# A change to a kernel

A Trainium2 kernel in raw Bass. Each change is traced through the code before it is run; then its result is given, and at the end why.

## The inputs

From the reference program:

~~~python
D_MODEL = 1024
BATCH = 1
SEQ = 1024
DEPTH = 1
HEAD_DIM = 64
N_ATTN_HEADS = 12
ATTN_WIDTH = N_ATTN_HEADS * HEAD_DIM
CONV_CHANNELS = D_MODEL // 4
MIX_WIDTH = ATTN_WIDTH + CONV_CHANNELS
IN_WIDTH = 3 * ATTN_WIDTH + 2 * CONV_CHANNELS
CONV_WIDTH = 31
DILATED_BRANCHES = ((128, 1), (512, 4), (2048, 16))
ATTN_BLOCK = 128
ROPE_THETA = 500000.0
ROPE_DIM = HEAD_DIM // 4
N_EXPERTS = 32
TOP_K = 4
D_FF = D_MODEL
SWIGLU_LIMIT = 7.0
SWIGLU_ALPHA = 1.702
MOE_BLOCK = 128
PLE_DIM = 256
NORM_EPS = 1e-6
kernel_name = "hymba_dilated_conformer_moe_ple_layer"
_drawn_inputs = setup_inputs
def setup_inputs(seed: int = 0) -> dict:
    key = jax.random.key(seed)
    ks = jax.random.split(key, 24)
    f32 = jnp.float32
    nrm = lambda k, shape, scale: jax.random.normal(k, shape, f32) * scale
    gain = lambda k, shape: 1.0 + 0.05 * jax.random.normal(k, shape, f32)
    x = jax.random.normal(ks[0], (BATCH, SEQ, D_MODEL), f32)
    p = jax.random.normal(ks[1], (DEPTH, BATCH, SEQ, PLE_DIM), f32)
    offsets = jax.random.randint(ks[2], (BATCH, 1), 0, 4096, dtype=jnp.int32)
    positions = offsets + jnp.arange(SEQ, dtype=jnp.int32)[None, :]
    return {
        "x": x,
        "p": p,
        "positions": positions,
        "g_mix_pre": gain(ks[3], (DEPTH, D_MODEL)),
        "w_in": nrm(ks[4], (DEPTH, D_MODEL, IN_WIDTH), D_MODEL ** -0.5),
        "w_dw": nrm(ks[5], (DEPTH, CONV_WIDTH, 1, CONV_CHANNELS), CONV_WIDTH ** -0.5),
        "b_dw": nrm(ks[6], (DEPTH, CONV_CHANNELS), 0.01),
        "g_conv_ln": gain(ks[7], (DEPTH, CONV_CHANNELS)),
        "b_conv_ln": nrm(ks[8], (DEPTH, CONV_CHANNELS), 0.01),
        "w_out": nrm(ks[9], (DEPTH, MIX_WIDTH, D_MODEL), MIX_WIDTH ** -0.5),
        "g_mix_post": gain(ks[10], (DEPTH, D_MODEL)),
        "g_ffn_pre": gain(ks[11], (DEPTH, D_MODEL)),
        "w_router": nrm(ks[12], (DEPTH, D_MODEL, N_EXPERTS), D_MODEL ** -0.5),
        "b_router": nrm(ks[13], (DEPTH, N_EXPERTS), 0.01),
        "w_gate_up": nrm(ks[14], (DEPTH, N_EXPERTS, D_MODEL, 2 * D_FF), D_MODEL ** -0.5),
        "b_gate_up": nrm(ks[15], (DEPTH, N_EXPERTS, 2 * D_FF), 0.01),
        "w_down": nrm(ks[16], (DEPTH, N_EXPERTS, D_FF, D_MODEL), D_FF ** -0.5),
        "b_down": nrm(ks[17], (DEPTH, N_EXPERTS, D_MODEL), 0.01),
        "g_ffn_post": gain(ks[18], (DEPTH, D_MODEL)),
        "w_ple": nrm(ks[19], (DEPTH, PLE_DIM, D_MODEL), PLE_DIM ** -0.5),
        "w_ple_gate": nrm(ks[20], (DEPTH, D_MODEL, D_MODEL), D_MODEL ** -0.5),
        "g_ple_post": gain(ks[21], (DEPTH, D_MODEL)),
    }
def setup_inputs(seed=0):
    import zlib
    import numpy as np
    out = dict(_drawn_inputs(seed))
    spreads = {}
    factors = {'b_gate_up': 8.0, 'b_down': 8.0}
    for name, (base, spread) in spreads.items():
        noise = np.random.default_rng([zlib.crc32(name.encode()), seed]).standard_normal(out[name].shape)
        drawn = base * np.exp(spread * noise) if base else spread * noise
        out[name] = __import__('jax').numpy.asarray(drawn.astype(out[name].dtype))
    for name, factor in factors.items():
        out[name] = (out[name] * factor).astype(out[name].dtype)
    return out
~~~

## The kernel

This version passes the check below. Parts that the changes do not touch are left out, as marked.

~~~python
from contextlib import ExitStack
import concourse.bass as bass
from concourse import mybir
P = 128
F32 = mybir.dt.float32
F32R = mybir.dt.float32r
I32 = mybir.dt.int32
U32 = mybir.dt.uint32
ALU = mybir.AluOpType
ACT = mybir.ActivationFunctionType
T = 1024
D = 1024
NT = T // P
KD = D // P
# ... lines 15 to 19 left out
TAPS = 31
TAPS_PER_PAIR = (TAPS - 1) // PAIRS
E = 32
TOPK = 4
DFF = 1024
PLE = 256
EPS = 1e-6
# ... lines 27 to 29 left out
TAIL = 32
GROUPS = P // TAIL
MAX_ITEMS = E + T * TOPK // (P + TAIL + 1)
MAX_BLOCKS = E + T * TOPK // P
# ... lines 34 to 44 left out
class Count:
    def __init__(self, start=0):
        self.start, self.n = start, 0
    def up(self, k=1):
        self.n += k
        return self.start + self.n
# ... lines 51 to 58 left out
def layer(nc, x, p_in, positions, g_mix_pre, w_in, w_dw, b_dw, g_conv_ln, b_conv_ln, w_out, g_mix_post,
# ... lines 60 to 62 left out
    with outer:
        stack = [outer]
        def sb(name, shape, dt=F32):
            return stack[-1].enter_context(nc.sbuf_tensor(name, shape, dt))
        def sem(name):
            return outer.enter_context(nc.semaphore(name))
        bank = outer.enter_context(nc.psum_tensor("bank", [P, 8, 512], F32))
        def banks(b, n=1):
            return bank[:, b:b + n, :].rearrange("p b c -> p (b c)")
        h1_dram = nc.dram_tensor("h1_scratch", (T, D), F32, kind="Internal").ap()
        u2_dram = nc.dram_tensor("u2_scratch", (T, D), F32, kind="Internal").ap()
        list_dram = nc.dram_tensor("token_list", (E * T + P, 1), I32, kind="Internal").ap()
        y_dram = nc.dram_tensor("expert_rows", (MAX_BLOCKS * P + P, D), F32, kind="Internal").ap()
# ... lines 76 to 78 left out
        ident = cst[:, 0:128]
# ... lines 80 to 84 left out
        ones = sb("ones", [P, P])
        row_of = sb("row_of", [P, NT, TOPK], I32)
        gate = sb("gate", [P, NT, TOPK])
        small = sb("small", [P, P * 8])
# ... lines 89 to 94 stand in the diff
        xall = sb("xall", [P, NT, D])
        mixT = xall
        uT = sb("uT", [P, KD, T])
# ... lines 98 to 100 left out
        wq = sb("wq", [P, KD, P])
        wk = sb("wk", [P, KD, P])
        qraw = sb("qraw", [P, T])
        rotc = sb("rotc", [P, T])
        qsw = sb("qsw", [P, T])
        qT = [sb(f"qT{i}", [P, T]) for i in range(2)]
        kT = [sb(f"kT{i}", [P, T]) for i in range(2)]
        S = [sb(f"S{i}", [P, T]) for i in range(4)]
        PT = sb("PT", [P, 2, 2, 512])
        mlog = sb("mlog", [P, T])
# ... lines 111 to 117 stand in the diff
        cvec = small[:, 400:406].rearrange("p (k c) -> p k c", k=3)
        wconv = raw[:, 0:2].rearrange("p a b c -> p (a b c)").rearrange("p (k n) -> p k n", k=KD)
        V = raw[:, 0:3].rearrange("p a b c -> p (a b c)").rearrange("p (t n) -> p t n", t=NT)
        wv = xall[:, 0:PAIRS].rearrange("p a b -> p (a b)").rearrange("p (k n) -> p k n", k=KD)
        bias_all = raw[:, 3:6].rearrange("p a b c -> p (a b c)")[0:E, 0:3 * D]
        bias_top = raw[:, 3:6].rearrange("p a b c -> p (a b c)")[0:E, 3 * D:6 * D]
# ... lines 124 to 176 left out
        ysb = sb("ysb", [P, D])
# ... lines 178 to 186 left out
        xt = sb("xt", [P, KD, TAIL])
        htail = sb("htail", [P, KD, TAIL])
# ... lines 189 to 192 left out
        gat_t = sb("gat_t", [P, 256])
        upc_t = sb("upc_t", [P, 256])
        sig_t = sb("sig_t", [P, 256])
        hid_t = sb("hid_t", [P, 256])
        ysb_t = sb("ysb_t", [P, 256])
        stack.pop()
        moe.close()
        fin = ExitStack()
        outer.enter_context(fin)
# ... lines 202 to 226 stand in the diff
        wc_in = sem("wc_in")
        tables_in = sem("tables_in")
# ... lines 229 to 235 stand in the diff
        xn_even = sem("xn_even")
# ... lines 237 to 243 stand in the diff
        conv_step = sem("conv_step")
        angle_step = sem("angle_step")
        trig_ready = sem("trig_ready")
# ... lines 247 to 253 stand in the diff
        qk_ready = sem("qk_ready")
        v_done = sem("v_done")
# ... lines 256 to 307 left out
        y_out = sem("y_out")
# ... lines 309 to 332 left out
        ytail_out = sem("ytail_out")
# ... lines 334 to 336 left out
        bias_out = sem("bias_out")
        bias_zero = sem("bias_zero")
# ... lines 339 to 358 stand in the diff
                    YROW: (MAX_BLOCKS - 1) * P}
        def read(eng, n, what):
            return eng.value_load(tab[0:1, bass.ds(n * 8 + what, 1)], min_val=0, max_val=ITEM_MAX[what])
        def hold(eng, s, value):
            eng.wait_ge(s, value)
            eng.sem_inc(tick, 1)
        A3 = 5
        N3 = 7
        R3 = 23
        M_AT, RANK_AT = 10, 14
# ... lines 369 to 375 stand in the diff
        def part(i):
            return 1 if i < 4 else 2
# ... lines 378 to 445 left out
        def gate_bank(q):
            return banks(2 + q % 2)
# ... lines 448 to 463 stand in the diff
            def turn_rows(n):
                pe.wait_ge(xg_in, 16 * n + 16)
                pe.wait_ge(xlo_ready, n)
                for k in range(KD):
                    mm = pe.transpose(banks(XT, 2)[:, k * P:k * P + P], xg[:, k * P:k * P + P], ident)
                mm.then_inc(xt4_done, 1)
            def turn_tail_rows(n, k1):
                hold(pe, xlo_ready, n)
# ... lines 472 to 566 left out
            def body(n, k1, tail):
                nk1 = k1 + tail
                for c in range(PIECES):
# ... lines 570 to 586 left out
                    if c == 7:
                        if tail:
                            hold(pe, ht_ready, 4 * k1 + 4)
                        with pe.If(nxt2 > 0):
                            hold(pe, xt_ready, nk1 + 1)
# ... lines 592 to 596 left out
            items.run(body)
# ... lines 598 to 663 stand in the diff
            dve.tensor_reduce(sel[:], ident.rearrange("p (j m) -> p m j", j=GROUPS), mybir.AxisListType.X,
# ... lines 665 to 713 left out
            def tail_rows(k1):
                dve.wait_ge(tail_free, PIECES * k1 + PIECES)
                dve.wait_ge(bias_d_in, 64 * k1 + 64)
                dve.wait_ge(ytail_out, 64 * k1)
# ... lines 718 to 765 left out
            items.run(body)
# ... lines 767 to 835 stand in the diff
            for t in range(NT):
# ... lines 837 to 842 left out
                    "(k p) n -> p k n", p=P)).then_inc(wk_in, 16)
# ... lines 844 to 850 stand in the diff
            load_q(0)
# ... lines 852 to 886 left out
            sp.dma_start(list_dram[0:E * T].rearrange("(p n) o -> p (n o)", p=P), zero_i).then_inc(list_zero, 16)
            for c in range(3, RAW):
                expert_piece(sp, 0, c, c)
            for t in range(NT):
# ... lines 891 to 896 left out
                sp.dma_start(h1_dram[t * P:t * P + P, :], h1[s][:]).then_inc(h1_out[s], 16)
# ... lines 898 to 910 left out
            def bias_rows(e, k):
                lo, hi = (0, 2 * DFF) if k == 0 else (2 * DFF, 3 * DFF)
                sp.dma_start(bsp[0:2, lo:hi].bitcast(F32),
                             bias_dram[bass.ds(e, 1), :, lo:hi].rearrange("e t n -> (e t) n")).then_inc(bias_in[k], 16)
# ... lines 915 to 946 left out
            all_pieces = sp.snap(read(sp, P - 1, BEFORE) * PIECES, min_val=0, max_val=MAX_ITEMS * PIECES)
# ... lines 948 to 983 stand in the diff
                pool.dma_start(cvec[:, k], col(v[0], 2), allow_slow_non_contiguous=True).then_inc(taps_in, 16)
# ... lines 985 to 988 left out
            for g in range(PAIRS):
                for m in range(2):
                    pool.wait_ge(raw_ready, group(g, 2 * m + 1) + 1)
                    pool.wait_ge(qk_ready, 2 * g + m)
                    pool.tensor_tensor(rotc[:], qraw[:], cosT[:], ALU.mult).then_inc(cos_part, 1)
            pool.wait_ge(qk_ready, 2 * PAIRS)
            pool.memset(zero_i, 0).then_inc(zero_set, 1)
            pool.wait_ge(list_zero, 16)
            with pool.Fori(0, NT) as t:
                hold(pool, pick3, R3 * t + R3)
                for k in range(TOPK):
                    pool.indirect_dma_start(out=list_dram, out_offset=bass.IndirectOffsetOnAxis(
                        ap=row_i[:, k:k + 1], axis=0), in_=tid_i[:], in_offset=None).then_inc(ids_out, 16)
            pool.wait_ge(ids_out, 16 * TOPK * NT)
# ... lines 1003 to 1009 left out
            def prepare(n):
                row = read(pool, n, ROW)
                pool.wait_ge(xt4_done, n)
                pool.dma_start(ids[:], list_dram[bass.ds(row, P), :]).then_inc(ids_in, 16)
                hold(pool, ids_in, 16 * n + 16)
                pool.indirect_dma_start(out=xg[:], out_offset=None, in_=u2_dram,
                                        in_offset=bass.IndirectOffsetOnAxis(ap=ids[:], axis=0)).then_inc(xg_in, 16)
                with pool.If(read(pool, n, TWO) > 0):
# ... lines 1018 to 1020 left out
                    pool.dma_start(ids_t[0:TAIL], list_dram[bass.ds(row + P, TAIL), :]).then_inc(ids_t_in, 16)
                    hold(pool, ids_t_in, 16 * k + 16)
                    pool.indirect_dma_start(out=xgt[0:TAIL], out_offset=None, in_=u2_dram,
                                            in_offset=bass.IndirectOffsetOnAxis(ap=ids_t[0:TAIL], axis=0)
# ... lines 1025 to 1029 left out
                    for j in range(GROUPS):
                        pool.dma_start(bias_d[j * TAIL:j * TAIL + TAIL],
                                       b_down[0, bass.ds(e, 1), j * 256:j * 256 + 256].rearrange("e n -> (e n)")
                                       .partition_broadcast(TAIL)).then_inc(bias_d_in, 16)
            prepare(0)
            with pool.Fori(0, 2) as o:
                with pool.If(read(pool, o * GROUP, LIVE) > 0):
# ... lines 1037 to 1045 stand in the diff
            pe.wait_ge(cst_in, 16)
            for t in range(NT):
# ... lines 1048 to 1050 left out
                for k in range(KD):
                    mm = pe.transpose(banks(2 * (t % 4), 2)[:, k * P:k * P + P], S[t % 4][:, k * P:k * P + P], ident)
# ... lines 1053 to 1087 left out
            def scores(s, c):
# ... lines 1089 to 1091 left out
                if i == 0 and c == 0:
                    pe.wait_ge(qk_ready, 2 * g + 2)
# ... lines 1094 to 1263 left out
            pe.matmul(banks(0)[:, 0:E], ones[:], Macc[:], start=True, stop=True).then_inc(cnt_done, 1)
            pe.wait_ge(e3, TWO_STEP)
            pe.matmul(banks(1)[:, 0:1], tri, item[:, TWO:TWO + 1], start=True, stop=True).then_inc(n2_done, 1)
            pe.transpose(banks(7)[:, 0:P], ident, ident).then_inc(stage3_end, 1)
# ... lines 1268 to 1272 left out
        def _(act):
            def square_x(t):
# ... lines 1275 to 1277 left out
                act.activation(PT[:, t % 2].rearrange("p h n -> p (h n)"), xall[:, t], ACT.Square,
                               accum_out=stat[:, t:t + 1]).then_inc(x_stat, 1)
            def scale_x(t):
                act.wait_ge(x_var, 2 * t + 2)
                act.activation(stat[:, 8 + t:9 + t], stat[:, 16 + t:17 + t], ACT.Sqrt).then_inc(x_rstd, 1)
                if t % 2 == 0:
# ... lines 1284 to 1286 left out
                    act.activation(S[t % 4][:], xall[:, t], ACT.Copy, scale=stat[:, 8 + t:9 + t]).then_inc(xn_even, 1)
# ... lines 1288 to 1292 left out
            for c in range(2):
                act.wait_ge(cproj_done, c + 1)
                act.activation(PT[:, c].rearrange("p h n -> p (h n)"), banks(4 * c + 2, 2), ACT.Sigmoid).then_inc(sig_ready, 1)
# ... lines 1296 to 1298 left out
            def qk_raw(pair, j, bank_no):
                act.wait_ge(proj_done, group(pair, j) + 1)
                act.wait_ge(qk_ready, 2 * pair + j // 2)
# ... lines 1302 to 1306 left out
            for t in range(NT):
                act.wait_ge(v_done, t + 1)
                act.activation(V[:, t], banks(4 + 2 * (t % 2), 2)[:, 0:AW], ACT.Copy).then_inc(v_ready, 1)
                if t == 3:
                    act.wait_ge(bias_raw_in, 48)
                    act.activation(bias_top.bitcast(F32R), bias_all, ACT.Copy).then_inc(bias_hi, 1)
            def exp(s):
                n = (s % NT + 1) * P
                for h in range(2):
                    b = 2 * (s % 2) + h
                    act.wait_ge(negmax, 2 * s + h + 1)
                    act.activation(S[b][:, 0:n], S[b][:, 0:n], ACT.Exp, bias=stat[:, 32 + b:33 + b],
                                   accum_out=stat[:, 36 + b:37 + b]).then_inc(exp_done, 1)
            def probs(s):
                i = s % NT
                n = width(i, 0)
                for h in range(2):
                    act.wait_ge(pt_done, 2 * chunk(s, 0) + h + 1)
                    act.activation(PT[:, 0, h, 0:n], banks(4 + h)[:, 0:n], ACT.Copy).then_inc(pt_act, 1)
            def mix(s):
                g, i = s // NT, s % NT
                act.wait_ge(pv_done, s + 1)
# ... lines 1329 to 1335 stand in the diff
            for s in range(LASTP):
                if s > 0:
# ... lines 1338 to 1345 left out
                if s == SQUARES:
                    act.wait_ge(ln_dve, 4)
                    for c in range(2):
                        act.activation(glu[:, c, 0:T], conv[:, c], ACT.Square).then_inc(ln_act, 1)
                if s == ROOT:
                    act.wait_ge(ln_dve, 7)
                    act.activation(glu[:, 1, 0:T], glu[:, 0, 0:T], ACT.Sqrt).then_inc(ln_act, 1)
                if s == GATES:
                    for c in range(2):
                        act.wait_ge(ln_dve, 9 + 2 * c)
                        act.activation(glu[:, c, 0:T], conv[:, c], ACT.Sigmoid).then_inc(ln_act, 1)
            def rows_in(t):
# ... lines 1358 to 1361 left out
                act.activation(h1[t % 2][:], banks(2, 2), ACT.Copy).then_inc(a3, 1)
                act.wait_ge(a3, A3 * t + 1)
                act.activation(junk3[:], h1[t % 2][:], ACT.Square, accum_out=st3[:, t % 2, 0:1]).then_inc(a3, 1)
            def root_mix(t):
                act.wait_ge(norm3, N3 * t + 2)
                act.activation(st3[:, t % 2, 2:3], st3[:, t % 2, 1:2], ACT.Sqrt).then_inc(a3, 1)
            def square_h(t):
                act.wait_ge(a3, A3 * t + 3)
                act.wait_ge(norm3, N3 * t + 4)
                act.activation(junk3[:], h1[t % 2][:], ACT.Square, accum_out=st3[:, t % 2, 3:4]).then_inc(a3, 1)
            def root_h(t):
                act.wait_ge(norm3, N3 * t + 6)
                act.activation(st3[:, t % 2, 5:6], st3[:, t % 2, 4:5], ACT.Sqrt).then_inc(a3, 1)
            def columns_u2(t, half):
                act.wait_ge(u2t_done, 2 * t + half + 1)
                act.activation(u2T[:, 4 * half:4 * half + 4].rearrange("p k n -> p (k n)"),
                               banks(4 + half if t == NT - 1 else 7), ACT.Copy).then_inc(u2t_ready, 1)
# ... lines 1379 to 1424 left out
            def hidden(n, j):
                act.wait_ge(ht_done, 4 * n + j + 1)
                act.activation(hhi[:, 2 * j:2 * j + 2].rearrange("p k n -> p (k n)"), banks(HT)[:, 0:256],
                               ACT.Copy).then_inc(hhi_ready, 1)
            def tail_sigmoid(k1, j):
                act.wait_ge(gat_t_ready, 4 * k1 + j + 1)
                act.activation(sig_t[0:TAIL], gat_t[0:TAIL], ACT.Sigmoid, scale=ALPHA).then_inc(sig_t_done, 1)
            def tail_hidden(k1, j):
                act.wait_ge(htt_done, 4 * k1 + j + 1)
                act.activation(htail[:, 2 * j:2 * j + 2].rearrange("p k n -> p (k n)"), banks(XT)[:, 0:2 * TAIL],
                               ACT.Copy).then_inc(ht_ready, 1)
            def rows_out(n, row):
                act.wait_ge(y_out, 16 * n)
                for d in range(2):
                    act.wait_ge(y_done, n + 1) if d == 0 else act.wait_ge(w_free, PIECES * n + PIECES)
                    act.activation(ysb[:, d * 512:d * 512 + 512], banks(d), ACT.Copy).then_inc(y_used[d], 1)
                act.wait_ge(y_used[1], n + 1)
                act.dma_start(y_dram[bass.ds(row, P), :], ysb[:]).then_inc(y_out, 16)
            def tail_rows_out(k1, row):
                act.wait_ge(ytail_ready, k1 + 1)
                for j in range(GROUPS):
                    act.dma_start(y_dram[bass.ds(row + P, TAIL), j * 256:j * 256 + 256],
                                  ysb_t[j * TAIL:j * TAIL + TAIL]).then_inc(ytail_out, 16)
# ... lines 1448 to 1456 left out
            def body(n, k1, tail):
                nk1 = k1 + tail
                for c in range(PIECES):
# ... lines 1460 to 1489 left out
                        tail_rows_out(k1, row)
                    if c == 11:
# ... lines 1492 to 1500 stand in the diff
            dve.wait_ge(cst_in, 16)
            dve.wait_ge(vec_in, 32)
            def stat_x(t):
                dve.wait_ge(x_stat, t + 1)
                dve.tensor_scalar(stat[:, 24 + t:25 + t], stat[:, t:t + 1], 1.0 / D, EPS, ALU.mult, ALU.add).then_inc(x_var, 1)
                dve.wait_ge(x_var, 2 * t + 1)
                dve.reciprocal(stat[:, 16 + t:17 + t], stat[:, 24 + t:25 + t]).then_inc(x_var, 1)
# ... lines 1508 to 1512 left out
            def columns_x(t):
                dve.wait_ge(xt_done, t + 1)
                dve.tensor_tensor(uT[:, :, t * P:t * P + P],
                                  banks(2 * (t % 4), 2).rearrange("p (k n) -> p k n", k=KD),
                                  gpre.unsqueeze(2).to_broadcast([P, KD, P]), ALU.mult).then_inc(ut_ready, 1)
# ... lines 1518 to 1527 left out
            dve.tensor_copy(posf[:], qT[0][:].bitcast(I32)).then_inc(angle_step, 1)
            dve.wait_ge(angle_step, a.up())
            dve.tensor_scalar(ang[:], posf[:], freq, None, ALU.mult).then_inc(angle_step, 1)
            dve.wait_ge(angle_step, a.up())
            for turn, dst in ((0.0, rs), (0.25, rc)):
                dve.tensor_scalar(kk[:], ang[:], 1.0 / TWO_PI, turn, ALU.mult, ALU.add).then_inc(angle_step, 1)
                dve.wait_ge(angle_step, a.up())
                dve.tensor_scalar(kk[:], kk[:], ROUND, ROUND, ALU.add, ALU.subtract).then_inc(angle_step, 1)
                dve.wait_ge(angle_step, a.up())
                dve.scalar_tensor_tensor(out=dst[:], in0=kk[:], scalar=-C1, in1=ang[:], op0=ALU.mult,
                                         op1=ALU.add).then_inc(angle_step, 1)
                dve.wait_ge(angle_step, a.up())
                dve.scalar_tensor_tensor(out=dst[:], in0=kk[:], scalar=-C2, in1=dst[:], op0=ALU.mult,
                                         op1=ALU.add).then_inc(angle_step, 1)
                dve.wait_ge(angle_step, a.up())
                dve.scalar_tensor_tensor(out=dst[:], in0=kk[:], scalar=-C3, in1=dst[:], op0=ALU.mult,
                                         op1=ALU.add).then_inc(angle_step, 1)
                dve.wait_ge(angle_step, a.up())
                dve.tensor_scalar(dst[:], dst[:], turn * TWO_PI, PI_IN, ALU.add, ALU.min).then_inc(angle_step, 1)
                dve.wait_ge(angle_step, a.up())
# ... lines 1548 to 1554 stand in the diff
                dve.tensor_tensor(glu[:, c, TAPS - 1:], banks(4 * c, 2), PT[:, c].rearrange("p h n -> p (h n)"),
                                  ALU.mult).then_inc(glu_ready, 1)
            for c in range(2):
                dve.wait_ge(glu_ready, c + 1)
                dve.tensor_scalar(conv[:, c], glu[:, c, TAPS - 1:], wdw[:, c, TAPS - 1:TAPS], cvec[:, 0, c:c + 1],
                                  ALU.mult, ALU.add).then_inc(conv_step, 1)
            def tap(j):
                for c in range(2):
                    dve.wait_ge(conv_step, 2 * j + c + 1)
                    dve.scalar_tensor_tensor(out=conv[:, c], in0=glu[:, c, j:j + T], scalar=wdw[:, c, j:j + 1],
                                             in1=conv[:, c], op0=ALU.mult, op1=ALU.add).then_inc(conv_step, 1)
            def rotate(g, m):
                dst = (qT, kT)[m][g % 2]
                dve.wait_ge(swap_in, 64 * (2 * g + m + 1))
                dve.tensor_tensor(dst[:], qsw[:], sinT[:], ALU.mult).then_inc(rot_step, 1)
                dve.wait_ge(rot_step, 2 * g + m + 1)
                dve.wait_ge(cos_part, 2 * g + m + 1)
                dve.tensor_tensor(dst[:], dst[:], rotc[:], ALU.add).then_inc(qk_ready, 1)
# ... lines 1573 to 1586 left out
            def mask(s, c):
# ... lines 1588 to 1592 left out
                for h in range(2):
# ... lines 1594 to 1600 left out
                    dve.tensor_tensor_reduce(out=S[b][:, c * 512:c * 512 + w], in0=score_bank(s, c, h)[:, 0:w],
                                             in1=mlog[:, T - n + c * 512:T - n + c * 512 + w], scale=1.0, scalar=NEG,
                                             op0=ALU.add, op1=ALU.max, accum_out=mx).then_inc(mask_done, 1)
# ... lines 1604 to 1676 left out
            def mix_var(t):
                st = st3[:, t % 2]
# ... lines 1679 to 1692 left out
            def h_var(t):
                st = st3[:, t % 2]
# ... lines 1695 to 1857 left out
    half = _ROPE_DIM // 2
# ... lines 1859 to 1890 left out
~~~

## The check

Each version is built for the chip and then run in the instruction-level simulator with its race detector on. The run must end, and the outputs must be finite and agree with the reference within bounds. A version can fail by a data race, a semaphore race, a deadlock, NaN or inf, wrong values, a read of memory that it has not written, or a refusal by the build. The simulator fills memory that was never written with NaN and refuses most reads of bytes that still belong to an earlier tile.

## Change 1, to the kernel above

~~~diff
--- before.py
+++ after.py
@@ -89,6 +89,7 @@
         tab = small[0:1, :].bitcast(I32)
         raw = sb("raw", [P, RAW, 4, 512])
         zeros = sb("zeros", [P, 256])
+        conv = sb("conv", [P, 2, T])
         pre = ExitStack()
         outer.enter_context(pre)
         stack.append(pre)
@@ -111,7 +112,6 @@
         cosT = sb("cosT", [P, T])
         sinT = sb("sinT", [P, T])
         glu = sb("glu", [P, 2, TAPS - 1 + T])
-        conv = sb("conv", [P, 2, T])
         stat = small[:, 2 * P:2 * P + 64]
         gpre = small[:, 320:320 + KD]
         wdw = small[:, 336:336 + 2 * TAPS].rearrange("p (c k) -> p c k", c=2)
@@ -202,25 +202,26 @@
         stack.append(fin)
         wpg = raw[:, 0:4].rearrange("p a b c -> p (a b c)").rearrange("p (k n) -> p k n", k=KD)
         wpl = raw[:, 4].rearrange("p b c -> p (b c)").rearrange("p (k n) -> p k n", k=2)
+        ptile = conv[:].rearrange("p c (t n) -> p (c t) n", n=PLE)
+        pl = sb("pl", [P, NT, D])
+        h2T = [sb(f"h2T{i}", [P, KD, P]) for i in range(2)]
+        pT = [sb(f"pT{i}", [P, 2, P]) for i in range(2)]
         yg = [sb(f"yg{i}", [P, TOPK, D]) for i in range(2)]
-        rsel = sb("rsel", [P, 2, TOPK], I32)
-        h2 = [sb(f"h2_{i}", [P, D]) for i in range(2)]
-        pt = [sb(f"pt{i}", [P, PLE]) for i in range(2)]
-        h2T = sb("h2T", [P, KD, P])
-        pT = sb("pT", [P, 2, P])
+        gfp = sb("gfp", [P, D])
+        gpp = sb("gpp", [P, D])
+        h2 = [sb(f"h2_{i}", [P, D]) for i in range(4)]
         sg5 = sb("sg5", [P, D])
         ffn = sb("ffn", [P, D])
         ple = sb("ple", [P, D])
         junk5 = sb("junk5", [P, D])
-        gfp = sb("gfp", [P, D])
-        gpp = sb("gpp", [P, D])
-        st5 = sb("st5", [P, 2, 8])
+        junk6 = sb("junk6", [P, D])
+        st5 = sb("st5", [P, NT, 8])
         stack.pop()
         fin.close()
         tick = sem("tick")
         cst_in = sem("cst_in")
         vec_in = sem("vec_in")
-        zeros_set = sem("zeros_set")
+        pool_set = sem("pool_set")
         rows_zero = sem("rows_zero")
         taps_in = sem("taps_in")
         x_in = [sem(f"x_in{i}") for i in range(4)]
@@ -229,7 +230,6 @@
         wq_in = sem("wq_in")
         wk_in = sem("wk_in")
         wv_in = sem("wv_in")
-        ones_set = sem("ones_set")
         x_stat = sem("x_stat")
         x_var = sem("x_var")
         x_rstd = sem("x_rstd")
@@ -237,7 +237,6 @@
         xn_odd = sem("xn_odd")
         xt_done = sem("xt_done")
         ut_ready = sem("ut_ready")
-        glu_pad = sem("glu_pad")
         cproj_done = sem("cproj_done")
         sig_ready = sem("sig_ready")
         glu_ready = sem("glu_ready")
@@ -247,7 +246,6 @@
         sign_set = sem("sign_set")
         proj_done = sem("proj_done")
         raw_ready = sem("raw_ready")
-        swap_zero = sem("swap_zero")
         swap_in = sem("swap_in")
         cos_part = sem("cos_part")
         rot_step = sem("rot_step")
@@ -339,20 +337,24 @@
         bias_in = [sem(f"bias_in{k}") for k in range(2)]
         bias_used = [sem(f"bias_used{k}") for k in range(2)]
         stage4_end = sem("stage4_end")
-        w5_in = sem("w5_in")
+        wpg_in = sem("wpg_in")
+        p5_in = sem("p5_in")
         gain5_in = sem("gain5_in")
-        rsel_set = sem("rsel_set")
+        tp_done = sem("tp_done")
+        pt_ready = sem("pt_ready")
+        pp_done = sem("pp_done")
+        pl_ready = sem("pl_ready")
         yg_in = [sem(f"yg_in{i}") for i in range(2)]
-        h5_in = [sem(f"h5_in{i}") for i in range(2)]
+        h5_in = [sem(f"h5_in{i}") for i in range(4)]
         ffn_dve = sem("ffn_dve")
         ffn_act = sem("ffn_act")
+        sg_done = sem("sg_done")
         ple_dve = sem("ple_dve")
         ple_act = sem("ple_act")
-        ple_read = sem("ple_read")
         t5_done = sem("t5_done")
         t5_ready = sem("t5_ready")
         g5_done = sem("g5_done")
-        out_dma = [sem(f"out_dma{i}") for i in range(2)]
+        out_dma = sem("out_dma")
         block = outer.enter_context(nc.Block())
         EXPERT, ROW, TWO, NTWO, LIVE, BEFORE, START, YROW = range(8)
         ITEM_MAX = {EXPERT: E - 1, ROW: E * T - P, TWO: 1, NTWO: MAX_ITEMS, LIVE: 1, BEFORE: MAX_ITEMS,
@@ -369,7 +371,7 @@
         LASTP = (PAIRS - 1) * NT
         OUT_K = ((0, 1, 2, 3), tuple(k for k in range(4, KD) if k != PAIRS - 1))
         F5 = 8
-        L5 = 4
+        L5 = 5
         TWO_STEP = 42
         TABLE_STEP = 48
         STEPS = PAIRS * NT
@@ -448,16 +450,13 @@
         XT, SUM, HT, ACC = 4, 5, 6, 7
         AHEAD = 4
         def pool_fin(pool):
-            def fetch5(i, s):
-                t = 2 * i + s
-                hold(pool, rsel_set, t + 1)
+            for t in range(NT):
+                if t >= 2:
+                    pool.wait_ge(ffn_dve, F5 * (t - 2) + TOPK)
                 for k in range(TOPK):
-                    pool.indirect_dma_start(out=yg[s][:, k], out_offset=None, in_=y_dram,
-                                            in_offset=bass.IndirectOffsetOnAxis(ap=rsel[:, s, k:k + 1], axis=0)
-                                            ).then_inc(yg_in[s], 16)
-            with pool.Fori(0, NT // 2) as i:
-                fetch5(i, 0)
-                fetch5(i, 1)
+                    pool.indirect_dma_start(out=yg[t % 2][:, k], out_offset=None, in_=y_dram,
+                                            in_offset=bass.IndirectOffsetOnAxis(ap=row_of[:, t, k:k + 1], axis=0)
+                                            ).then_inc(yg_in[t % 2], 16)
         def experts_pe(pe):
             pe.wait_ge(bias_zero, 2)
             pe.wait_ge(sel_set, 1)
@@ -598,66 +597,117 @@
             pe.transpose(banks(HT)[:, 0:P], ident, ident).then_inc(stage4_end, 1)
             pe.wait_ge(stage4_end, 4)
         def out_pe(pe):
-            pe.wait_ge(w5_in, 32)
-            def turn5(i, s):
-                t = 2 * i + s
+            def turn_p(t):
+                if t >= 2:
+                    pe.wait_ge(pt_ready, t - 1)
+                for k in range(2):
+                    mm = pe.transpose(banks(t % 2)[:, k * P:k * P + P], ptile[:, t, k * P:k * P + P], ident)
+                mm.then_inc(tp_done, 1)
+            def p_product(t):
+                pe.wait_ge(pt_ready, t + 1)
+                if t >= 2:
+                    pe.wait_ge(pl_ready, t - 1)
+                for half in range(2):
+                    for k in range(2):
+                        mm = pe.matmul(banks(2 + 2 * (t % 2) + half), pT[t % 2][:, k], wpl[:, k, half * 512:half * 512 + 512],
+                                       start=(k == 0), stop=(k == 1))
+                mm.then_inc(pp_done, 1)
+            def turn_h(t):
                 pe.wait_ge(ffn_dve, F5 * t + F5)
+                if t == 0:
+                    pe.wait_ge(pt_ready, NT)
+                else:
+                    pe.wait_ge(t5_ready, t)
                 for k in range(KD):
-                    pe.transpose(banks(0, 2)[:, k * P:k * P + P], h2[s][:, k * P:k * P + P], ident)
-                for k in range(2):
-                    mm = pe.transpose(banks(2)[:, k * P:k * P + P], pt[s][:, k * P:k * P + P], ident)
+                    mm = pe.transpose(banks(0, 2)[:, k * P:k * P + P], h2[t % 4][:, k * P:k * P + P], ident)
                 mm.then_inc(t5_done, 1)
-                pe.wait_ge(t5_ready, 2 * t + 2)
-                pe.wait_ge(ple_read, t)
-                for half in range(2):
-                    for k in range(KD):
-                        pe.matmul(banks(4 + half), h2T[:, k], wpg[:, k, half * 512:half * 512 + 512],
-                                  start=(k == 0), stop=(k == KD - 1))
-                    for k in range(2):
-                        mm = pe.matmul(banks(6 + half), pT[:, k], wpl[:, k, half * 512:half * 512 + 512],
-                                       start=(k == 0), stop=(k == 1))
-                mm.then_inc(g5_done, 1)
-            with pe.Fori(0, NT // 2) as i:
-                turn5(i, 0)
-                turn5(i, 1)
+            def gate_half(t, half):
+                if half == 0:
+                    pe.wait_ge(t5_ready, t + 1)
+                    if t >= 2:
+                        pe.wait_ge(sg_done, t - 1)
+                    else:
+                        pe.wait_ge(pl_ready, NT)
+                for k in range(KD):
+                    mm = pe.matmul(banks(4 + 2 * (t % 2) + half), h2T[t % 2][:, k], wpg[:, k, half * 512:half * 512 + 512],
+                                   start=(k == 0), stop=(k == KD - 1))
+                return mm
+            pe.wait_ge(p5_in, 32)
+            turn_p(0)
+            for t in range(NT):
+                if t + 1 < NT:
+                    turn_p(t + 1)
+                p_product(t)
+            pe.wait_ge(wpg_in, 16)
+            turn_h(0)
+            for t in range(NT):
+                gate_half(t, 0)
+                if t + 1 < NT:
+                    turn_h(t + 1)
+                gate_half(t, 1).then_inc(g5_done, 1)
         def act_fin(act):
             act.activation(ysb[:, 0:1], ysb[:, 1:2], ACT.Copy).then_inc(stage4_end, 1)
             act.wait_ge(stage4_end, 4)
-            def ffn_part(i, s):
-                t = 2 * i + s
+            def columns_p(t):
+                act.wait_ge(tp_done, t + 1)
+                if t >= 2:
+                    act.wait_ge(pp_done, t - 1)
+                act.activation(pT[t % 2][:].rearrange("p k n -> p (k n)"), banks(t % 2)[:, 0:2 * P],
+                               ACT.Copy).then_inc(pt_ready, 1)
+            def rows_p(t):
+                act.wait_ge(pp_done, t + 1)
+                act.activation(pl[:, t], banks(2 + 2 * (t % 2), 2), ACT.Copy).then_inc(pl_ready, 1)
+            def square_ffn(t):
                 act.wait_ge(ffn_act, 2 * t)
-                act.wait_ge(ffn_dve, F5 * t + 4)
-                act.activation(junk5[:], ffn[:], ACT.Square, accum_out=st5[:, s, 0:1]).then_inc(ffn_act, 1)
-                act.wait_ge(ffn_dve, F5 * t + 6)
-                act.activation(st5[:, s, 2:3], st5[:, s, 1:2], ACT.Sqrt).then_inc(ffn_act, 1)
-            def columns5(i, s):
-                act.wait_ge(t5_done, 2 * i + s + 1)
-                act.activation(h2T[:].rearrange("p k n -> p (k n)"), banks(0, 2), ACT.Copy).then_inc(t5_ready, 1)
-                act.activation(pT[:].rearrange("p k n -> p (k n)"), banks(2)[:, 0:2 * P], ACT.Copy).then_inc(t5_ready, 1)
-            def gates5(i, s):
-                t = 2 * i + s
+                act.wait_ge(ffn_dve, F5 * t + TOPK)
+                act.activation(junk5[:], ffn[:], ACT.Square, accum_out=st5[:, t, 0:1]).then_inc(ffn_act, 1)
+            def root_ffn(t):
+                act.wait_ge(ffn_dve, F5 * t + TOPK + 2)
+                act.activation(st5[:, t, 2:3], st5[:, t, 1:2], ACT.Sqrt).then_inc(ffn_act, 1)
+            def columns_h(t):
+                act.wait_ge(t5_done, t + 1)
+                if t >= 2:
+                    act.wait_ge(g5_done, t - 1)
+                act.activation(h2T[t % 2][:].rearrange("p k n -> p (k n)"), banks(0, 2), ACT.Copy).then_inc(t5_ready, 1)
+            def gates(t):
                 act.wait_ge(g5_done, t + 1)
-                act.wait_ge(ple_act, 3 * t)
-                act.activation(sg5[:], banks(4, 2), ACT.Sigmoid).then_inc(ple_act, 1)
-            def ple_part(i, s):
-                t = 2 * i + s
-                act.wait_ge(ple_read, t + 1)
-                act.activation(sg5[:], ple[:], ACT.Square, accum_out=st5[:, s, 3:4]).then_inc(ple_act, 1)
-                act.wait_ge(ple_dve, L5 * t + 2)
-                act.activation(st5[:, s, 5:6], st5[:, s, 4:5], ACT.Sqrt).then_inc(ple_act, 1)
-            def two_tiles(i, s, j, r):
-                ffn_part(j, r)
-                gates5(i, s)
-                columns5(j, r)
-                ple_part(i, s)
-            ffn_part(0, 0)
-            columns5(0, 0)
-            with act.Fori(0, NT // 2 - 1) as i:
-                two_tiles(i, 0, i, 1)
-                two_tiles(i, 1, i + 1, 0)
-            two_tiles(NT // 2 - 1, 0, NT // 2 - 1, 1)
-            gates5(NT // 2 - 1, 1)
-            ple_part(NT // 2 - 1, 1)
+                if t >= 1:
+                    act.wait_ge(ple_dve, L5 * (t - 1) + 1)
+                act.activation(sg5[:], banks(4 + 2 * (t % 2), 2), ACT.Sigmoid).then_inc(sg_done, 1)
+            def square_ple(t):
+                act.wait_ge(ple_act, 2 * t)
+                act.wait_ge(ple_dve, L5 * t + 1)
+                act.activation(junk6[:], ple[:], ACT.Square, accum_out=st5[:, t, 3:4]).then_inc(ple_act, 1)
+            def root_ple(t):
+                act.wait_ge(ple_dve, L5 * t + 3)
+                act.activation(st5[:, t, 5:6], st5[:, t, 4:5], ACT.Sqrt).then_inc(ple_act, 1)
+            columns_p(0)
+            for t in range(NT):
+                if t + 1 < NT:
+                    columns_p(t + 1)
+                rows_p(t)
+                if t == 5:
+                    square_ffn(0)
+                    root_ffn(0)
+            columns_h(0)
+            square_ffn(1)
+            root_ffn(1)
+            for t in range(NT):
+                if t >= 1:
+                    gates(t - 1)
+                if t + 2 < NT:
+                    square_ffn(t + 2)
+                if t >= 1:
+                    square_ple(t - 1)
+                if t + 1 < NT:
+                    columns_h(t + 1)
+                if t + 2 < NT:
+                    root_ffn(t + 2)
+                if t >= 1:
+                    root_ple(t - 1)
+            gates(NT - 1)
+            square_ple(NT - 1)
+            root_ple(NT - 1)
         def experts_dve(dve):
             dve.memset(one_r[:].bitcast(F32), 1.0).then_inc(bias_zero, 1)
             dve.memset(bsp[:].bitcast(F32), 0.0).then_inc(bias_zero, 1)
@@ -767,69 +817,68 @@
             dve.memset(gat[:, 0:1], 0.0).then_inc(stage4_end, 1)
             dve.wait_ge(stage4_end, 4)
         def out_dve(dve):
-            def pick(i, s):
-                t = 2 * i + s
-                dve.tensor_copy(rsel[:, s], row_of[:, bass.ds(t, 1)].rearrange("p t k -> p (t k)")).then_inc(rsel_set, 1)
-            def ffn_part(i, s, following=True):
-                t = 2 * i + s
+            def combine(t):
                 n = Count(F5 * t)
                 dve.wait_ge(ffn_dve, n.up(0))
-                dve.wait_ge(yg_in[s], 16 * TOPK * (i + 1))
-                gt = gate[:, bass.ds(t, 1)].rearrange("p t k -> p (t k)")
-                dve.tensor_scalar(ffn[:], yg[s][:, 0], gt[:, 0:1], None, ALU.mult).then_inc(ffn_dve, 1)
-                dve.wait_ge(ffn_dve, n.up())
+                dve.wait_ge(yg_in[t % 2], 16 * TOPK * (t // 2 + 1))
+                dve.tensor_scalar(ffn[:], yg[t % 2][:, 0], gate[:, t, 0:1], None, ALU.mult).then_inc(ffn_dve, 1)
                 for k in range(1, TOPK):
-                    dve.scalar_tensor_tensor(out=ffn[:], in0=yg[s][:, k], scalar=gt[:, k:k + 1], in1=ffn[:],
+                    dve.wait_ge(ffn_dve, n.up())
+                    dve.scalar_tensor_tensor(out=ffn[:], in0=yg[t % 2][:, k], scalar=gate[:, t, k:k + 1], in1=ffn[:],
                                              op0=ALU.mult, op1=ALU.add).then_inc(ffn_dve, 1)
-                    dve.wait_ge(ffn_dve, n.up())
-                if following:
-                    pick(i + 1, s)
+            def ffn_var(t):
+                st = st5[:, t]
                 dve.wait_ge(ffn_act, 2 * t + 1)
-                dve.tensor_scalar(st5[:, s, 1:2], st5[:, s, 0:1], 1.0 / D, EPS, ALU.mult, ALU.add).then_inc(ffn_dve, 1)
-                dve.wait_ge(ffn_dve, n.up())
-                dve.reciprocal(st5[:, s, 1:2], st5[:, s, 1:2]).then_inc(ffn_dve, 1)
-                n.up()
+                dve.tensor_scalar(st[:, 1:2], st[:, 0:1], 1.0 / D, EPS, ALU.mult, ALU.add).then_inc(ffn_dve, 1)
+                dve.wait_ge(ffn_dve, F5 * t + TOPK + 1)
+                dve.reciprocal(st[:, 1:2], st[:, 1:2]).then_inc(ffn_dve, 1)
+            def ffn_norm(t):
+                if t == 0:
+                    dve.wait_ge(gain5_in, 32)
                 dve.wait_ge(ffn_act, 2 * t + 2)
-                dve.scalar_tensor_tensor(out=ffn[:], in0=ffn[:], scalar=st5[:, s, 2:3], in1=gfp[:],
+                dve.scalar_tensor_tensor(out=ffn[:], in0=ffn[:], scalar=st5[:, t, 2:3], in1=gfp[:],
                                          op0=ALU.mult, op1=ALU.mult).then_inc(ffn_dve, 1)
-                dve.wait_ge(ffn_dve, n.up())
-                dve.wait_ge(h5_in[s], 32 * i + 32)
-                dve.tensor_tensor(h2[s][:], h2[s][:], ffn[:], ALU.add).then_inc(ffn_dve, 1)
-                n.up()
-                assert n.n == F5, n.n
-            def ple_part(i, s):
-                t = 2 * i + s
-                n = Count(L5 * t)
-                dve.wait_ge(ple_act, 3 * t + 1)
-                dve.wait_ge(ple_dve, n.up(0))
-                dve.tensor_tensor(ple[:], banks(6, 2), sg5[:], ALU.mult).then_inc(ple_read, 1)
-                dve.wait_ge(ple_act, 3 * t + 2)
-                dve.tensor_scalar(st5[:, s, 4:5], st5[:, s, 3:4], 1.0 / D, EPS, ALU.mult, ALU.add).then_inc(ple_dve, 1)
-                dve.wait_ge(ple_dve, n.up())
-                dve.reciprocal(st5[:, s, 4:5], st5[:, s, 4:5]).then_inc(ple_dve, 1)
-                n.up()
-                dve.wait_ge(ple_act, 3 * t + 3)
-                dve.scalar_tensor_tensor(out=ple[:], in0=ple[:], scalar=st5[:, s, 5:6], in1=gpp[:],
+                dve.wait_ge(ffn_dve, F5 * t + TOPK + 3)
+                dve.wait_ge(h5_in[t % 4], 16 * (t // 4 + 1))
+                dve.tensor_tensor(h2[t % 4][:], h2[t % 4][:], ffn[:], ALU.add).then_inc(ffn_dve, 1)
+            def gated_ple(t):
+                dve.wait_ge(sg_done, t + 1)
+                dve.wait_ge(ple_dve, L5 * t)
+                if t == 0:
+                    dve.wait_ge(pl_ready, NT)
+                dve.tensor_tensor(ple[:], pl[:, t], sg5[:], ALU.mult).then_inc(ple_dve, 1)
+            def ple_var(t):
+                st = st5[:, t]
+                dve.wait_ge(ple_act, 2 * t + 1)
+                dve.tensor_scalar(st[:, 4:5], st[:, 3:4], 1.0 / D, EPS, ALU.mult, ALU.add).then_inc(ple_dve, 1)
+                dve.wait_ge(ple_dve, L5 * t + 2)
+                dve.reciprocal(st[:, 4:5], st[:, 4:5]).then_inc(ple_dve, 1)
+            def ple_norm(t):
+                dve.wait_ge(ple_act, 2 * t + 2)
+                dve.scalar_tensor_tensor(out=ple[:], in0=ple[:], scalar=st5[:, t, 5:6], in1=gpp[:],
                                          op0=ALU.mult, op1=ALU.mult).then_inc(ple_dve, 1)
-                dve.wait_ge(ple_dve, n.up())
-                dve.tensor_tensor(h2[s][:], h2[s][:], ple[:], ALU.add).then_inc(ple_dve, 1)
-                n.up()
-                assert n.n == L5, n.n
-            pick(0, 0)
-            pick(0, 1)
-            dve.wait_ge(gain5_in, 32)
-            ffn_part(0, 0)
-            def pair5(i, following=True):
-                ffn_part(i, 1)
-                ple_part(i, 0)
-                ffn_part(i + 1, 0, following)
-                ple_part(i, 1)
-            with dve.Fori(0, NT // 2 - 2) as i:
-                pair5(i)
-            pair5(NT // 2 - 2, False)
-            ffn_part(NT // 2 - 1, 1, False)
-            ple_part(NT // 2 - 1, 0)
-            ple_part(NT // 2 - 1, 1)
+                dve.wait_ge(ple_dve, L5 * t + 4)
+                dve.tensor_tensor(h2[t % 4][:], h2[t % 4][:], ple[:], ALU.add).then_inc(ple_dve, 1)
+            for t in range(2):
+                combine(t)
+                ffn_var(t)
+                ffn_norm(t)
+            for t in range(NT):
+                if t + 2 < NT:
+                    combine(t + 2)
+                if t >= 1:
+                    gated_ple(t - 1)
+                if t + 2 < NT:
+                    ffn_var(t + 2)
+                if t >= 1:
+                    ple_var(t - 1)
+                if t + 2 < NT:
+                    ffn_norm(t + 2)
+                if t >= 1:
+                    ple_norm(t - 1)
+            gated_ple(NT - 1)
+            ple_var(NT - 1)
+            ple_norm(NT - 1)
         @block.sync
         def _(sp):
             sp.dma_start(cst[:], consts).then_inc(cst_in, 16)
@@ -844,7 +893,7 @@
             def swap(g, m):
                 half = HD // 8
                 sp.wait_ge(raw_ready, group(g, 2 * m + 1) + 1)
-                sp.wait_ge(qk_ready, 2 * g + m) if g or m else sp.wait_ge(swap_zero, 1)
+                sp.wait_ge(qk_ready, 2 * g + m) if g or m else sp.wait_ge(pool_set, 4)
                 for r in (0, HD):
                     sp.dma_start(qsw[r:r + half], qraw[r + half:r + 2 * half]).then_inc(swap_in, 16)
                     sp.dma_start(qsw[r + half:r + 2 * half], qraw[r:r + half]).then_inc(swap_in, 16)
@@ -948,36 +997,30 @@
             all_tails = sp.snap(read(sp, P - 1, NTWO) * PIECES, min_val=0, max_val=MAX_ITEMS * PIECES)
             hold(sp, lo_ready, all_pieces)
             hold(sp, tail_free, all_tails)
-            sp.dma_start(wpg[:], w_ple_gate[0].rearrange("(k p) n -> p k n", p=P)).then_inc(w5_in, 16)
-            sp.dma_start(wpl[:], w_ple[0].rearrange("(k p) n -> p k n", p=P)).then_inc(w5_in, 16)
+            sp.dma_start(ptile, p_in[0, 0].rearrange("(t p) n -> p t n", p=P)).then_inc(p5_in, 16)
+            sp.dma_start(wpl, w_ple[0].rearrange("(k p) n -> p k n", p=P)).then_inc(p5_in, 16)
+            sp.dma_start(wpg, w_ple_gate[0].rearrange("(k p) n -> p k n", p=P)).then_inc(wpg_in, 16)
             sp.wait_ge(stage4_end, 4)
             sp.dma_start(gfp[:], g_ffn_post[0].partition_broadcast(P)).then_inc(gain5_in, 16)
+            def load5(t):
+                sp.dma_start(h2[t % 4][:], h1_dram[t * P:t * P + P, :]).then_inc(h5_in[t % 4], 16)
+            load5(0)
             sp.dma_start(gpp[:], g_ple_post[0].partition_broadcast(P)).then_inc(gain5_in, 16)
-            def load5(i, s):
-                t = 2 * i + s
-                sp.dma_start(h2[s][:], h1_dram[bass.ds(t * P, P), :]).then_inc(h5_in[s], 16)
-                sp.dma_start(pt[s][:], p_in[0, 0, bass.ds(t * P, P), :]).then_inc(h5_in[s], 16)
-            def store5(i, s):
-                t = 2 * i + s
+            for t in range(1, 4):
+                load5(t)
+            for t in range(NT):
                 sp.wait_ge(ple_dve, L5 * t + L5)
-                sp.dma_start(out[0, bass.ds(t * P, P), :], h2[s][:]).then_inc(out_dma[s], 16)
-            load5(0, 0)
-            load5(0, 1)
-            with sp.Fori(0, NT // 2 - 1) as i:
-                for s in range(2):
-                    store5(i, s)
-                    sp.wait_ge(out_dma[s], 16 * i + 16)
-                    load5(i + 1, s)
-            for s in range(2):
-                store5(NT // 2 - 1, s)
-            for s in range(2):
-                sp.wait_ge(out_dma[s], 16 * NT // 2)
+                sp.dma_start(out[0, t * P:t * P + P, :], h2[t % 4][:]).then_inc(out_dma, 16)
+                if t + 4 < NT:
+                    sp.wait_ge(out_dma, 16 * (t + 1))
+                    load5(t + 4)
+            sp.wait_ge(out_dma, 16 * NT)
         @block.gpsimd
         def _(pool):
-            pool.memset(zeros[:], 0.0).then_inc(zeros_set, 1)
-            pool.memset(ones[:], 1.0).then_inc(ones_set, 1)
-            pool.memset(glu[:, :, 0:TAPS - 1], 0.0).then_inc(glu_pad, 1)
-            pool.memset(qsw[:], 0.0).then_inc(swap_zero, 1)
+            pool.memset(zeros[:], 0.0).then_inc(pool_set, 1)
+            pool.memset(ones[:], 1.0).then_inc(pool_set, 1)
+            pool.memset(glu[:, :, 0:TAPS - 1], 0.0).then_inc(pool_set, 1)
+            pool.memset(qsw[:], 0.0).then_inc(pool_set, 1)
             pool.dma_start(gpre, col(g_mix_pre[0], KD), allow_slow_non_contiguous=True).then_inc(vec_in, 16)
             pool.dma_start(qT[0][:].bitcast(I32), positions[0].partition_broadcast(P)).then_inc(vec_in, 16)
             for k, v in enumerate((b_dw, g_conv_ln, b_conv_ln)):
@@ -1037,9 +1080,12 @@
                     with pool.Fori(o * GROUP, o * GROUP + GROUP) as n:
                         with pool.If(read(pool, n + 1, LIVE) > 0):
                             prepare(n + 1)
-            pool.wait_ge(stage4_end, 3)
+            stored = pool.snap(read(pool, P - 1, BEFORE) * 16, min_val=0, max_val=MAX_ITEMS * 16)
+            stored_t = pool.snap(read(pool, P - 1, NTWO) * 64, min_val=0, max_val=MAX_ITEMS * 64)
             pool.memset(ids[:], 0).then_inc(stage4_end, 1)
             pool.wait_ge(stage4_end, 4)
+            hold(pool, y_out, stored)
+            hold(pool, ytail_out, stored_t)
             pool_fin(pool)
         @block.tensor
         def _(pe):
@@ -1329,7 +1375,7 @@
                 act.activation(mixT[:, g, i * P:i * P + P], banks(6)[:, 0:P], ACT.Copy).then_inc(mix_ready, 1)
             exp(0)
             qk_raw(1, 0, 7)
-            act.wait_ge(zeros_set, 1)
+            act.wait_ge(pool_set, 1)
             reps = (MAX_BLOCKS + 1) * D // 256
             act.dma_start(y_dram.rearrange("(p r) (c n) -> p (r c) n", p=P, n=256),
                           zeros[:].unsqueeze(1).to_broadcast([P, reps, 256])).then_inc(rows_zero, 16)
@@ -1492,9 +1538,6 @@
                         with act.If(nxt2 > 0):
                             tail_sigmoid(nk1, 0)
             items.run(body)
-            stored = read(act, P - 1, BEFORE) * 16, read(act, P - 1, NTWO) * 64
-            act.wait_ge(y_out, stored[0])
-            act.wait_ge(ytail_out, stored[1])
             act_fin(act)
         @block.vector
         def _(dve):
@@ -1548,7 +1591,7 @@
             dve.tensor_scalar(rs[:], rs[:], -PI_IN, None, ALU.max).then_inc(angle_step, 1)
             dve.tensor_scalar(rc[:], rc[:], -PI_IN, None, ALU.max).then_inc(angle_step, 1)
             dve.tensor_reduce(stat[:, 56:57], rotm, mybir.AxisListType.X, ALU.add).then_inc(sign_set, 1)
-            dve.wait_ge(glu_pad, 1)
+            dve.wait_ge(pool_set, 3)
             dve.wait_ge(taps_in, 80)
             for c in range(2):
                 dve.wait_ge(sig_ready, c + 1)
~~~

### Trace

1. The hunks in order.
 - `conv` (8 KiB a partition) moves from `pre` to the outer scope.
 - The `fin` buffers are redone: `ptile` is a view of `conv`; `pl`, two `h2T`, two `pT`, four `h2`, `junk6`; `st5` is per tile.
 - Pool's four start-up semaphores become `pool_set`; the last-stage semaphores are renamed; `L5` becomes 5.
 - `pool_fin` gathers straight from `row_of[:, t, k:k+1]`, unrolled.
 - `out_pe`, `act_fin` and `out_dve` are rewritten: PLE products first (banks 0-5), then gates in banks 4-7.
 - `swap` waits `pool_set` 4; SP loads `ptile`, `wpl`, `wpg`, and has a new load/store ring.
 - Pool loses `pool.wait_ge(stage4_end, 3)` and gains holds on `y_out` and `ytail_out` after `stage4_end` 4.
 - ACT waits `pool_set` 1; ACT loses its waits on `y_out` and `ytail_out` before `act_fin`; DVE waits `pool_set` 3.

2. Space. `fin` is 32 (`pl`) + 8 + 2 + 32 (`yg`) + 8 + 16 (`h2`) + 20 + 0.25, about 118 KiB. The printed `pre` buffers are larger: `xall` and `uT` alone take 64, and the rest of that list brings it past 140. `pre` plus `conv` is unchanged. The `moe` phase gains 8 KiB and its list is partly left out, so that total cannot be formed.

3. `ptile`. `"p c (t n) -> p (c t) n"` with n=256 gives 2 x 4 = 8 tiles, and the c step of 1024 equals 4 x 256. SP writes it after holding `lo_ready` and `tail_free` at all pieces, far behind the convolution's last use. PE reads after `p5_in` 32, which both `ptile` and `wpl` must supply. The name and the bytes are covered.

4. `pool_set`. Four memsets on one queue each add 1. The zero fill by ACT needs the first, DVE needs `glu`'s pad (third), SP's swap needs `qsw` (fourth). GpSimd's instructions are a FIFO on each core, and an instruction's completion counts all eight cores, so each count maps to its memset.

5. PLE product handshakes. PE: `turn_p(0)`, `turn_p(1)`, `p_product(0)` at `pt_ready` 1, `turn_p(2)` at `pt_ready` 1, `p_product(1)` at `pt_ready` 2. ACT: `columns_p(0)`, `columns_p(1)`, `rows_p(0)` at `pp_done` 1, `columns_p(2)` at `pp_done` 1. `p_product(2)` reuses banks 2-3 after `pl_ready` 1. The last trip, t=7, needs `pt_ready` 8 and `pl_ready` 6. No cycle appears. ACT stops at t=5 for `square_ffn(0)`, which needs `ffn_dve` 4, hence the gather; neither depends on later PE products.

6. Gates. `turn_h(0)` waits `pt_ready` 8 before reusing banks 0-1. `gate_half(0, 0)` waits `pl_ready` 8 before bank 4. At t=2 banks 4-5 are reused after `sg_done` 1. `columns_h(2)` waits `g5_done` 1 before rewriting `h2T[0]`. ACT's t=0 trip needs `ffn_dve` 20 (`combine(2)`) and `t5_done` 2, and PE gives the latter after `gate_half(0, 0)` and `ffn_dve` 16. That resolves.

7. Counts. A tile's FFN steps are 4 + 2 + 2 = 8 = `F5`; its PLE steps are 1 + 2 + 2 = 5 = `L5`. `ffn_norm` waits `F5*t+7` before the add, and `combine(t+1)` starts at `F5*(t+1)`, so `ffn` is not overwritten early. `yg[t%2]` is refilled after `F5*(t-2)+4`, when its fourth read is done. SP reloads `h2[0]` for t=4 after `out_dma` 16, with one store outstanding, so the full count means that store landed.

8. The removed ACT block: `act.wait_ge(y_out, stored[0])` and `act.wait_ge(ytail_out, stored[1])`. Besides making `y_dram` complete, what did they hold? `rows_out(n, row)` starts with `act.wait_ge(y_out, 16 * n)`, writes `ysb`, and ends with `act.dma_start(y_dram[...], ysb[:]).then_inc(y_out, 16)`. For n=0 it waits 0, and the DMA raises `y_out` to 16. For n=1 the wait of 16 protects `ysb` from the rewrite. With N items the final DMA raises it to 16N, and inside `rows_out` the largest wait is 16(N-1). Nothing printed in the loop waits for the last store; several lines of ACT's `body` are left out.

9. The next instructions are in `act_fin`: `act.activation(ysb[:, 0:1], ysb[:, 1:2], ACT.Copy).then_inc(stage4_end, 1)`. This writes column 0 of `ysb` while the last store may still be reading `ysb`. Does ACT's queue order the two? The store is issued from ACT but moved by the DMA engines; the Trainium skill's DMA page states that the ordering a kernel author has is the completion semaphore. The new `hold(pool, y_out, stored)` stands on Pool after `pool.wait_ge(stage4_end, 4)`, and that wait itself requires ACT's write to have happened. So the hold is strictly later than the write and cannot order it. The two accesses are unordered.

10. The same gap may go on. After `stage4_end` 4, SP loads `gfp` and `h2[0]`, and ACT and DVE write `fin` buffers. Those take space that `moe.close()` gave back, where `ysb` lived. The last stores out of `ysb` and `ysb_t` may be in flight; only Pool waits for them. `y_dram` itself is safe, since the gathers follow Pool's holds.

11. Pool's removed `stage4_end` 3. `prepare` of the last item issues an indirect DMA with `ap=ids[:]`, counted on `xg_in`. Pool then reaches `pool.memset(ids[:], 0)` with no printed wait on `xg_in`. Before, PE's end implied `xg_in` had arrived. If the offsets count as read until completion, this may be a second unordered pair.

12. Weighing. The new pipeline's handshakes, banks and counts close. The fault met first is step 9: ACT's marker write into `ysb` follows the last item's store from `ysb` with the guarding wait gone, on every run that has an item. Step 10 and step 11 add further pairs of the same kind. The `moe` space cannot be totalled and is a smaller risk. The forecast is that the race detector reports the `ysb` overwrite against the outgoing DMA.

Verdict before the run: it fails with a data race (chance of passing: 5 in 100).

### Result

The version failed with a data race.

~~~text
RaceCondition: Single-core race (core 0)
WRITE(ysb) without proper synchronization with prior op READ(ysb) that updates y_out to 608, but this WRITE only waited on y_out >= 592. The prior op is SDMA packets on HWDGE queue of Activation (qActDynamicHW) engines 0,1,2,3,4,5,6,7,8,9,10,11,12,13,14,15 (#70 on engine 0).
Prior Instruction I-6025 : ACT DMACopy out=[dt.float32@expert_rows_set:R[Activation_tmp_6023][[1024, 128], [1, 1024]], R64[Activation_bcreg1_lo:Activation_bcreg1_hi]] in=[dt.float32@ysb_set:[[1024, 128], [1, 1024]], R64[Activation_bcreg1_lo:Activation_bcreg1_hi]] queue=qActDynamicHW mode=Copy oob_is_err=True cce_op=AluOpType.bypass single_packet=False ant_dge_precooked=True  update:S[y_out]+=16
Current Instruction I-6296 : ACT Activation out=[dt.float32@ysb_set:[[1024, 128], [1, 1]]] in=[dt.float32@ysb_set+1:[[1024, 128], [1, 1]], 0, 1, 0] func=ActivationFunctionType.Copy  update:S[stage4_end]++1
~~~

## Trying a fix

Steps 9 to 11 found this: ACT's I-6296 waited only `y_out` 592, while I-6025 raises it to 608. ACT must wait for both stores' totals before its marker, which also protects the reused bytes. Pool's `ids` memset needs `stage4_end` 3 again.

~~~diff
--- before.py
+++ after.py
@@ -1083,4 +1083,5 @@
             stored = pool.snap(read(pool, P - 1, BEFORE) * 16, min_val=0, max_val=MAX_ITEMS * 16)
             stored_t = pool.snap(read(pool, P - 1, NTWO) * 64, min_val=0, max_val=MAX_ITEMS * 64)
+            pool.wait_ge(stage4_end, 3)
             pool.memset(ids[:], 0).then_inc(stage4_end, 1)
             pool.wait_ge(stage4_end, 4)
@@ -1539,4 +1540,7 @@
                             tail_sigmoid(nk1, 0)
             items.run(body)
+            stored = read(act, P - 1, BEFORE) * 16, read(act, P - 1, NTWO) * 64
+            act.wait_ge(y_out, stored[0])
+            act.wait_ge(ytail_out, stored[1])
             act_fin(act)
         @block.vector
~~~

ACT's marker now follows every store out of `ysb` and `ysb_t`, so `stage4_end` 4 also protects the buffers reused by the last stage. Pool's marker follows the other three, none of which needs Pool's, so no cycle arises. The totals are the ones the passing kernel used, and no bytes are added. The remaining risk is a fault in the rewritten last stage that the first message hid; its printed handshakes close. Chance of passing: 85 in 100.

The patched version passed the check.

The run confirms that ACT's restored waits close the reported pair; a chip was not run. They cure it and give up letting ACT start `act_fin` during the last stores, and leave Pool's two holds redundant. "Pool's `ids` memset needs `stage4_end` 3 again" is not proven, and it may add order. "ACT must wait for both stores' totals before its marker" is too strong for the reported pair: the marker writes only `ysb`, so the `y_out` wait alone orders it. "also protects the reused bytes" assumes addresses in left-out lines.

## Why change 1 failed

The rule is in the Trainium skill's DMA page: only a full completion semaphore shows that a transfer is done, whichever queue issued it. Before the change, `act.wait_ge(y_out, stored[0])` stood between the last store and the marker write. A wait placed behind `stage4_end` 4 cannot replace it, since that count includes the write.

A chip could be harmed: column 0 of the last item's rows might be stored with column 1's values (not run).

The trace in hindsight. The forecast of the trace was right. Steps 8 and 9 decided it and hold: the loop's largest wait falls one store short, and Pool's hold lies behind ACT's write. Step 10 is wrong to count DVE among the unordered writers: DVE's first write to a `fin` buffer, in `combine(0)`, waits on `yg_in`, which Pool's gathers raise only after its holds on `y_out` and `ytail_out`. Step 12 overreaches where it says flatly that steps 10 and 11 add further pairs, since step 11 was conditional and step 10 depended on addresses that are not printed. Step 2 left the `moe` total open, and the simulated run shows that the build found room. The failing run stopped at the first fault, and the patched version orders the accesses of both steps 10 and 11. A chip was not run.

To carry over. When a wait on an outgoing DMA's semaphore moves to another engine, check what the issuing engine writes next in the DMA's source, and whether the moved wait itself depends on that write.
